# A change to a kernel

A Trainium2 kernel in raw Bass. Each change is traced through the code before it is run; then its result is given, and at the end why.

## The inputs

From the reference program:

~~~python
D_MODEL = 2048
BATCH = 1
SEQ = 512
DEPTH = 2
GRID_W = 64
CTX_LEN = 256
HEAD_DIM = 128
N_Q_HEADS = 12
N_KV_HEADS = 4
GQA_GROUP = N_Q_HEADS // N_KV_HEADS
WINDOW = 128
BLOCK = WINDOW
ATTN_WIDTH = N_Q_HEADS * HEAD_DIM
KV_WIDTH = N_KV_HEADS * HEAD_DIM
FOURIER_WIDTH = D_MODEL - ATTN_WIDTH
FOURIER_GROUPS = 4
FOURIER_GROUP_DIM = FOURIER_WIDTH // FOURIER_GROUPS
MIX0_WIDTH = ATTN_WIDTH + FOURIER_WIDTH
SPLIT0 = (ATTN_WIDTH, ATTN_WIDTH + KV_WIDTH, ATTN_WIDTH + 2 * KV_WIDTH,
          ATTN_WIDTH + 2 * KV_WIDTH + FOURIER_WIDTH)
IN0_WIDTH = ATTN_WIDTH + 2 * KV_WIDTH + FOURIER_WIDTH + MIX0_WIDTH
POOL_WINDOWS = (2, 4, 8, 16)
POOL_GROUPS = len(POOL_WINDOWS)
POOL_WIDTH = D_MODEL
POOL_GROUP_DIM = POOL_WIDTH // POOL_GROUPS
IN1_WIDTH = 2 * POOL_WIDTH
ROPE_BASE = 10000.0
ROPE_PAIRS_PER_AXIS = HEAD_DIM // 4
RMS_EPS = 1e-6
kernel_name = "hybrid_swa_fourier_pool_prefix_dit"
_drawn_inputs = setup_inputs
def setup_inputs(seed: int = 0) -> dict:
    key = jax.random.key(seed)
    ks = jax.random.split(key, 20)
    D = D_MODEL
    nrm = jax.random.normal
    f32 = jnp.float32
    return {
        "x": nrm(ks[0], (BATCH, SEQ, D), f32),
        "c": nrm(ks[1], (BATCH, D), f32),
        "ctx": nrm(ks[2], (BATCH, CTX_LEN, D), f32),
        "c_ctx": nrm(ks[3], (D,), f32),
        "l0_norm": 1.0 + 0.1 * nrm(ks[4], (D,), f32),
        "l0_w_mod": nrm(ks[5], (D, 3 * D), f32) * (0.5 * D ** -0.5),
        "l0_b_mod": 0.02 * nrm(ks[6], (3 * D,), f32),
        "l0_w_in": nrm(ks[7], (D, IN0_WIDTH), f32) * D ** -0.5,
        "l0_sink": nrm(ks[8], (N_Q_HEADS,), f32),
        "l0_w_f": nrm(ks[9], (FOURIER_GROUPS, FOURIER_GROUP_DIM, FOURIER_GROUP_DIM), f32) * FOURIER_GROUP_DIM ** -0.5,
        "l0_w_out": nrm(ks[10], (MIX0_WIDTH, D), f32) * MIX0_WIDTH ** -0.5,
        "l1_norm": 1.0 + 0.1 * nrm(ks[11], (D,), f32),
        "l1_w_mod": nrm(ks[12], (D, 3 * D), f32) * (0.5 * D ** -0.5),
        "l1_b_mod": 0.02 * nrm(ks[13], (3 * D,), f32),
        "l1_w_in": nrm(ks[14], (D, IN1_WIDTH), f32) * D ** -0.5,
        "l1_w_grp": nrm(ks[15], (POOL_GROUPS, POOL_GROUP_DIM, POOL_GROUP_DIM), f32) * POOL_GROUP_DIM ** -0.5,
        "l1_scale": 1.0 + 0.1 * nrm(ks[16], (POOL_WIDTH,), f32),
        "l1_w_out": nrm(ks[17], (POOL_WIDTH, D), f32) * POOL_WIDTH ** -0.5,
        "final_norm": 1.0 + 0.1 * nrm(ks[18], (D,), f32),
    }
def setup_inputs(seed=0):
    import zlib
    import numpy as np
    out = dict(_drawn_inputs(seed))
    spreads = {}
    factors = {'ctx': 4.68,
     'l0_norm': 4.558,
     'l0_b_mod': 7.149,
     'l0_sink': 8.0,
     'l1_b_mod': 4.23,
     'l1_scale': 15.145,
     'l1_norm': 3.361}
    for name, (base, spread) in spreads.items():
        noise = np.random.default_rng([zlib.crc32(name.encode()), seed]).standard_normal(out[name].shape)
        drawn = base * np.exp(spread * noise) if base else spread * noise
        out[name] = __import__('jax').numpy.asarray(drawn.astype(out[name].dtype))
    for name, factor in factors.items():
        out[name] = (out[name] * factor).astype(out[name].dtype)
    return out
~~~

## The kernel

This version passes the check below. Parts that the changes do not touch are left out, as marked.

~~~python
from contextlib import ExitStack
import numpy as np
import concourse.bass as bass
from concourse import mybir
P = 128
D = 2048
SEQ = 512
CTX = 256
KT = D // P
GROUP = 4
COLS = GROUP * P
HALVES = KT // 2
HEADS, KV_HEADS = 12, 4
GQA = HEADS // KV_HEADS
BLOCKS = SEQ // P
CTX_TILES = CTX // P
STEPS = BLOCKS * GQA
FG = 4
POOL_WINDOWS = (16, 8, 4, 2)
PAD = 8
WIDE = SEQ + 2 * PAD
SCALE = float(P) ** -0.5
EPS = 1e-6
MASKED = -1.0e30
RAW_SLOTS = 4
# ... lines 26 to 34 stand in the diff
POOL_BANKS = (UPPER, LOWER, UPPER, LOWER)
M_V, M_F, M_Q, M_Z, M_O, M_U, M_O1, M_END = starts(1, 1, 3, 4, 4, 1, 2)
H_X, H_MIX0, H_L1, H_MIX1 = starts(2 * KT, KT, KT)
# ... lines 38 to 42 left out
V_C, V_BM0, V_BMB, V_G0, V_G1, V_GF, V_LS, V_SINK, V_ID, V_END = starts(
    2 * KT, 4 * KT, 4 * KT, KT, KT, KT, KT, HEADS, 2)
# ... lines 45 to 52 left out
        self.eng, self.sem, self.base, self.n = eng, sem, 0, 0
    def link(self, ins):
        self.n += 1
        ins.then_inc(self.sem, 1)
        self.eng.wait_ge(self.sem, self.base + self.n)
    def loop(self, i, per, first=0):
        self.before, self.per = self.n, per
# ... lines 60 to 65 left out
def score_width(k):
    first, end = block_tiles(k // GQA)
    return (end - first) * P + CTX + 1
# ... lines 69 to 84 stand in the diff
            return scope.enter_context(nc.sbuf_tensor(name, shape, dt))
        def sem(name):
            return whole.enter_context(nc.semaphore(name))
        raw = sb("raw", [P, RAW_SLOTS, 2, COLS], F32)
        w_hi = sb("w_hi", [P, 2, 2, COLS], F32R)
        w_lo = sb("w_lo", [P, 2, 2, COLS], F32R)
        h_hi = sb("h_hi", [P, KT, SEQ], F32R)
        h_lo = sb("h_lo", [P, KT, SEQ], F32R)
        main = sb("main", [P, KT, SEQ], F32)
        tmp = sb("tmp", [P, 2, WIDE], F32)
        scratch = sb("scratch", [P, SEQ], F32)
# ... lines 96 to 103 stand in the diff
        modv = sb("modv", [P, 4, KT], F32)
        gain = sb("gain", [P, 3, KT], F32)
        edges = sb("edges", [P, GROUP, 2, PAD], F32)
        stat = sb("stat", [P, 4, 2], F32)
        zbias = sb("zbias", [P, 2, GROUP], F32)
        modchunk = sb("modchunk", [P, 2, D // 2], F32)
        cond_row = sb("cond_row", [P, D], F32)
        rope = sb("rope", [P, 2, SEQ], F32)
# ... lines 112 to 118 left out
                hc_hi = sb("hc_hi", [P, KT, CTX], F32R, z)
                hc_lo = sb("hc_lo", [P, KT, CTX], F32R, z)
# ... lines 121 to 134 left out
                v_hi = sb("v_hi", [P, BLOCKS + CTX_TILES, P], F32R, z)
# ... lines 136 to 143 left out
        def kv_part(at, shape):
            n = int(np.prod(shape))
            view = kvmem[:, at:at + n]
            return view if len(shape) == 1 else view.rearrange("p (a b) -> p a b", a=shape[0])
        k_keys, k_values, k_kc, k_vc, k_rope, _ = starts(*[n * KV_HEADS for n in (SEQ, SEQ, CTX, CTX)], 2 * SEQ)
        keys = kv_part(k_keys, [KV_HEADS, SEQ])
        values = kv_part(k_values, [BLOCKS, KV_HEADS * P])
        keys_c = kv_part(k_kc, [KV_HEADS, CTX])
        values_c = kv_part(k_vc, [CTX_TILES, KV_HEADS * P])
        probs_cols = 5 * P + 1
# ... lines 154 to 159 stand in the diff
        rstd_c = kv_part(k_kc + SEQ, [CTX])
        mod_rows = kvmem[:, k_vc:k_vc + COLS]
        cond_cols = kv_part(k_vc + COLS, [KT, 32])
# ... lines 163 to 172 stand in the diff
            tiles, j = score_width(k) // P, k % GQA
            return (dst[:, 0:tiles, j * P:(j + 1) * P],
                    ps_flat[:, 6 * 512:6 * 512 + tiles * P].rearrange("p (t q) -> p t q", q=P))
# ... lines 176 to 188 stand in the diff
        cond_row_landed, cond_row_tanh = sem("cond_row_landed"), sem("cond_row_tanh")
        cond_row_ready = sem("cond_row_ready")
        squared, sq_summed, sq_added = sem("squared"), sem("sq_summed"), sem("sq_added")
        ssum_done, var_ready, rstd_ready = sem("ssum_done"), sem("var_ready"), sem("rstd_ready")
        hi_ready, lo_ready, weights_used = sem("hi_ready"), sem("lo_ready"), sem("weights_used")
        tile_ready, split_hi, split_done = sem("tile_ready"), sem("split_hi"), sem("split_done")
        bank_done, bank_free = sem("bank_done"), sem("bank_free")
        cbank_done, cbank_free = sem("cbank_done"), sem("cbank_free")
# ... lines 197 to 201 left out
        scores_done, negmax_ready = sem("scores_done"), sem("negmax_ready")
# ... lines 203 to 210 left out
        z_ready = sem("z_ready")
        tok_summed, tok_ready, root_ready = sem("tok_summed"), sem("tok_ready"), sem("root_ready")
# ... lines 213 to 233 stand in the diff
            sp.wait_ge(stored, 16 * (KT - len(LATE_POOL_TILES)))
        @block.gpsimd
# ... lines 236 to 247 stand in the diff
                for j in range(2):
                    pool.wait_ge(acc_step, q * 2 + (j - 1))
                    load(modb[q * 2 + j], j)
            for k, t in enumerate(LATE_POOL_TILES):
# ... lines 252 to 254 left out
                nc.gpsimd.tensor_tensor(main[:, t], main[:, t], rstd[:], ALU.mult).then_inc(pool_out, 1)
                pool.wait_ge(pool_out, k + 1)
                pool.dma_start(outT[t], main[:, t]).then_inc(pool_stored, 16)
            pool.wait_ge(pool_stored, 16 * len(LATE_POOL_TILES))
# ... lines 259 to 275 stand in the diff
            def split(index, x, dst, bias=None):
                act.wait_ge(tile_ready, index + 1 - (KT if index >= H_L1 else 0))
                if bias is None:
                    ins = nc.scalar.copy(dst, x)
                else:
                    ins = nc.scalar.activation(dst, x, ACT.Identity, bias=bias)
                ins.then_inc(split_hi, 1)
            def group(n, b, evac=None, ctx_banks=None, side=None, grp=0):
                for s in range(HALVES - 1):
                    hi(n, s + 2, grp=grp)
                    if side:
                        side(s)
                if evac:
                    for m in range(GROUP):
                        act.wait_ge(bank_done, b * GROUP + m + 1)
                        nc.scalar.copy(evac(m), ps[:, BANKS[b][m]]).then_inc(bank_free, 1)
                else:
                    act.wait_ge(bank_done, (b + 1) * GROUP)
                if ctx_banks:
# ... lines 295 to 339 stand in the diff
                    act.wait_ge(roped, free)
                act.wait_ge(bank_free, b * GROUP + k % GROUP + 1)
# ... lines 342 to 352 left out
            def piece(dst, src):
                nc.scalar.activation(dst, src, ACT.Identity).then_inc(piece_hi, 1)
            def keys_and_first_queries(i):
# ... lines 356 to 362 stand in the diff
            act.dma_start(dft_tok[:], dft_tok_in).then_inc(fft_landed, 16)
            def copy_mixers(s):
# ... lines 365 to 394 left out
            def tanh_bank(b, ready, m):
                act.wait_ge(bank_done, b * GROUP + (m + 1))
                act.wait_ge(tile_ready, ready + (m - 1))
                nc.scalar.activation(tmp[:, m % 2, 0:SEQ], ps[:, m], ACT.Tanh, scale=0.5).then_inc(tanh_done, 1)
            def residual_squares(b, added, t0):
                for m in range(GROUP):
                    act.wait_ge(bank_free, b * GROUP + (m + 1))
                    act.wait_ge(sq_added, added + (m + 1))
# ... lines 403 to 414 stand in the diff
                        if last and 2 * s < EARLY:
                            split(H_MIX0 + 2 * s, main[:, 2 * s], h_hi[:, 2 * s])
                            split(H_MIX0 + 2 * s + 1, main[:, 2 * s + 1], h_hi[:, 2 * s + 1])
# ... lines 418 to 530 left out
            nc.scalar.copy(rstd[:], ps[:, ROOT_BANKS[1]]).then_inc(root_copied, 1)
        @block.vector
        def _(dve):
            chain = Chain(dve, own)
# ... lines 535 to 541 stand in the diff
                dve.wait_ge(chunk_landed[half], (cg * GROUP + (j // 2 + 1)) * 16)
                nc.vector.tensor_tensor_reduce(
                    out=modchunk[:, half], in0=modchunk[:, half], in1=cond_row[:, half * (D // 2):(half + 1) * (D // 2)],
                    scale=0.5, scalar=0.0, op0=ALU.mult, op1=ALU.add,
                    accum_out=modacc[:, half, j // 2:j // 2 + 1]).then_inc(acc_step, 1)
# ... lines 547 to 565 left out
            def variance(k, sums, dst, n):
                if k > 2:
                    dve.wait_ge(ssum_done, k - 2)
                if k > 1:
                    dve.wait_ge(var_ready, k - 1)
                chain.link(nc.vector.tensor_scalar(scratch[:, 0:n], sums, 1.0 / D, EPS, ALU.mult, ALU.add))
                nc.vector.reciprocal(dst, scratch[:, 0:n]).then_inc(var_ready, 1)
            def normed(x, dst, g, r):
                nc.vector.scalar_tensor_tensor(out=dst, in0=x, scalar=g, in1=r, op0=ALU.mult,
                                               op1=ALU.mult).then_inc(tile_ready, 1)
            def split(index, x, hi_part, dst, shift=None):
                dve.wait_ge(split_hi, index + 1)
                h = hi_part.bitcast(F32)
                if shift is None:
                    ins = nc.vector.tensor_tensor(dst, x, h, ALU.subtract)
                else:
                    ins = nc.vector.scalar_tensor_tensor(out=dst, in0=x, scalar=shift, in1=h, op0=ALU.add,
                                                         op1=ALU.subtract)
                ins.then_inc(split_done, 1)
# ... lines 585 to 614 left out
            def gate_mix(b, done, t0, buf):
                for m in range(GROUP):
                    dve.wait_ge(tanh_done, done + (m + 1))
                    t = tmp[:, m % 2, 0:SEQ]
                    nc.vector.scalar_tensor_tensor(out=t, in0=t, scalar=1.0, in1=ps[:, m], op0=ALU.add,
                                                   op1=ALU.mult).then_inc(bank_free, 1)
                    dve.wait_ge(bank_free, b * GROUP + (m + 1))
                    nc.vector.scalar_tensor_tensor(out=buf[:, t0 + m], in0=buf[:, t0 + m], scalar=0.5, in1=t,
# ... lines 623 to 630 stand in the diff
                                                      op0=ALU.add, op1=ALU.mult))
            chain.link(nc.vector.tensor_scalar(cond[:], cond[:], 0.5, None, ALU.mult))
            nc.vector.tensor_copy(cond_cols[:, :, 0:2], cond[:]).then_inc(cond_ready, 1)
# ... lines 634 to 665 stand in the diff
                    nc.vector.tensor_copy(keys_c[:, m], ps[:, 4 + m // 2, (m % 2) * CTX:(m % 2 + 1) * CTX]
                                          ).then_inc(cbank_free, 1)
            def finish_values():
                for m in range(CTX_TILES):
                    dve.wait_ge(cbank_done, GROUP + m + 1)
# ... lines 671 to 677 left out
            def fourier_beside(s):
# ... lines 679 to 682 left out
                if 0 <= g < FG:
                    dve.wait_ge(odd_ready, g + 1)
# ... lines 685 to 693 stand in the diff
            fold(0)
            fold(1)
            group(G_Q, M_Q, side=fourier_beside)
            group(G_Q + 1, M_Q + 1, side=rotate_beside(GROUP, lambda m: main[:, GROUP + m]))
            def piece(count, dst, src, hi_part):
                dve.wait_ge(piece_hi, count)
                nc.vector.tensor_tensor(dst, src, hi_part.bitcast(F32), ALU.subtract).then_inc(piece_ready, 1)
# ... lines 701 to 709 left out
            def attention(i, first=False, last=False):
                for k in range(STEPS + 2):
                    par = k % 2
                    if k in BLOCK_SLOTS:
                        n = BLOCK_SLOTS.index(k)
                        dve.wait_ge(pv_done, i * BLOCKS + (n + 1))
                        nc.vector.tensor_scalar(main[:, bass.ds(i * GQA + FG, GQA), n * P:(n + 1) * P],
                                                ps[:, 7, P:512].rearrange("p (j q) -> p j q", j=GQA),
                                                1.0, None, ALU.mult).then_inc(y_done, 1)
                    if k < STEPS:
                        width = score_width(k)
                        dve.wait_ge(scores_done, i * STEPS + (k + 1))
                        chain.link(nc.vector.tensor_reduce(stat[:, 0, par:par + 1], ps_flat[:, S_END - width:S_END],
# ... lines 723 to 729 stand in the diff
                        s = UNIT_SLOTS.index(k)
                        lo(i + G_Z, s + 2)
# ... lines 732 to 842 left out
            for i in range(1, GROUP):
                group(G_U + i, None, lambda: normed_banks(i), side=pool_beside(i - 1))
            def bias_job(g, j):
                for r in range(2):
# ... lines 847 to 853 stand in the diff
                        ins = nc.vector.scalar_tensor_tensor(out=bias_acc[g % 2], in0=raw[:, j % RAW_SLOTS, r],
                                                             scalar=shift, in1=bias_acc[g % 2],
                                                             op0=ALU.mult, op1=ALU.add)
# ... lines 857 to 928 left out
        def _(pe):
            def mm(out, lhsT, rhs, start, stop):
                return nc.tensor.matmul(out, lhsT, rhs, start=start, stop=stop, skip_group_check=True)
# ... lines 932 to 935 left out
            def unit_bank(s, m, bank):
                for r in range(2):
                    kt, cols = 2 * s + r, slice(m * P, (m + 1) * P)
                    ins = three(ps[:, bank], w_hi[:, s % 2, r, cols], w_lo[:, s % 2, r, cols],
                                h_hi[:, kt], h_lo[:, kt], kt == 0, kt == KT - 1)
                return ins
            def context_bank(s, m):
                for r in range(2):
                    kt, cols = 2 * s + r, slice(m * P, (m + 1) * P)
                    ins = three(ps[:, 4 + m // 2, (m % 2) * CTX:(m % 2 + 1) * CTX], w_hi[:, s % 2, r, cols],
                                w_lo[:, s % 2, r, cols], hc_hi[:, kt], hc_lo[:, kt], kt == 0 and m % 2 == 0, kt == KT - 1)
                return ins
# ... lines 948 to 961 left out
            def group(n, b, split_base=None, beside=None):
                for s in range(HALVES):
                    if split_base is not None:
                        pe.wait_ge(split_done, split_base + 2 * s + 2)
                    if s == 0:
                        pe.wait_ge(bank_free, (b - 1) * GROUP)
                    for m in range(GROUP):
# ... lines 969 to 1017 stand in the diff
                    if s == 0 and m >= 2:
                        pe.wait_ge(cbank_free, 2 * m - 2)
                    ins = token_bank(s, m, BANKS[B_V][m])
# ... lines 1021 to 1076 left out
            def scores(i, k):
# ... lines 1078 to 1084 left out
                at, window, past = 512 - (end - first) * P, slice(first * P, end * P), slice(SEQ, SEQ + CTX)
                three(ps[:, 4, at:512], qh, ql, k_hi[:, window], k_lo[:, window], True, False)
                if n > first:
                    mm(ps[:, 4, at:at + P], identb, masks[:, 0], False, False)
                if end > n + 1:
# ... lines 1090 to 1097 stand in the diff
                    pe.wait_ge(y_done, i * BLOCKS + k // GQA)
# ... lines 1099 to 1215 left out
def stream(w, col_groups):
    parts = [w[:, g * COLS:(g + 1) * COLS].reshape(-1, 2, P, COLS).transpose(0, 2, 1, 3).reshape(-1, P, 2 * COLS)
             for g in col_groups]
    return np.concatenate(parts)
# ... lines 1220 to 1224 left out
    pairs = P // 4
# ... lines 1226 to 1244 left out
    edges = np.ones((GROUP, 2, PAD))
    for g, w in enumerate(POOL_WINDOWS):
        for e, first in enumerate((0, SEQ - PAD)):
# ... lines 1248 to 1256 left out
def layouts(x, c, ctx, c_ctx, l0_norm, l0_w_mod, l0_b_mod, l0_w_in, l0_sink, l0_w_f, l0_w_out,
# ... lines 1258 to 1261 left out
    out0 = stream(l0_w_out.reshape(KT, P, D)[mixed].reshape(D, D), range(4))
    down = range(GROUP - 1, -1, -1)
    in1 = stream(l1_w_in, down)
    grp = np.concatenate([stream(l1_w_grp[g], [0]) for g in down])
    gate1 = stream(l1_w_in, [GROUP + g for g in down])
# ... lines 1267 to 1274 stand in the diff
        per_partition(l0_norm), per_partition(l1_norm), per_partition(final_norm), per_partition(l1_scale.reshape(GROUP, D // GROUP)[list(down)].reshape(D)), sink,
# ... lines 1276 to 1285 stand in the diff
    import concourse.bacc as bacc
# ... lines 1287 to 1290 left out
    for name, a in {**layouts(**{k: np.asarray(v) for k, v in inputs.items()}), **constants()}.items():
        arrays[f"in_{name}"] = np.ascontiguousarray(a)
        args.append(nc.dram_tensor(f"in_{name}", a.shape, mybir.dt.from_np(a.dtype), kind="ExternalInput").ap())
# ... lines 1294 to 1297 left out
~~~

## The check

Each version is built for the chip and then run in the instruction-level simulator with its race detector on. The run must end, and the outputs must be finite and agree with the reference within bounds. A version can fail by a data race, a semaphore race, a deadlock, NaN or inf, wrong values, a read of memory that it has not written, or a refusal by the build. The simulator fills memory that was never written with NaN and refuses most reads of bytes that still belong to an earlier tile.

## Change 1, to the kernel above

~~~diff
--- before.py
+++ after.py
@@ -26,9 +26,11 @@
 def starts(*sizes):
     return np.cumsum((0,) + sizes).tolist()
 G_K, G_V, G_F, G_Q, G_Z, G_O, G_U, G_GRP, G_Z1, G_O1, G_END = starts(1, 1, 1, 3, 4, 4, 4, 1, 4, 4)
-MODS = 8
-MOD_UNITS = MODS * HALVES
-MOD_ROUNDS = MOD_UNITS // RAW_SLOTS
+PAIRS = KT // 2
+BATCHES = PAIRS * GROUP
+BATCH_SLOTS = 3
+RAW_LANDINGS = len(range(0, BATCHES, BATCH_SLOTS))
+assert RAW_LANDINGS == len(range(1, BATCHES, BATCH_SLOTS))
 B_K, B_V, B_F, B_Q, B_Z, B_O, B_U, B_Z1, B_O1 = starts(1, 1, 1, 3, 4, 4, 4, 4)
 LOWER, UPPER = (0, 1, 2, 3), (4, 5, 6, 7)
 BANKS = ([LOWER, (6, 7, 4, 5), (2, 3, 0, 1), UPPER, LOWER, UPPER] + [LOWER] * 4 + [UPPER, LOWER] * 8)
@@ -69,16 +71,24 @@
 UNIT_SLOTS = (2, 4, 6, 8, 10, 12, 13)
 QUERY_SLOTS = (1, 4, 7)
 JOB_SLOTS = (1, 3, 5, 7, 9, 11, 12, 13)
-BANK_STEPS = (2,) * STEPS + (4, 4)
+BANK_STEPS = (4,) + (2,) * (STEPS - 1) + (3, 3)
 BLOCK_SLOTS = (4, 7, 10, 13)
 LATE_POOL_TILES = (0, 1, 2, 3)
 MIXER_SLOT, FFT_SLOT = 5, 1
+def opening_steps():
+    def lagging(first, lag):
+        return [min(max(0, -(-3 * (t + 1 - first) // 2)), max(0, t + 1 - lag)) for t in range(BATCHES)]
+    x, c = [0] + lagging(10, 6) + [28, 32], [0] + lagging(13, 8) + [28, 32]
+    return [(range(x[t], x[t + 1]), range(c[t], c[t + 1])) for t in range(BATCHES + 2)]
+OPENING = opening_steps()
+TURN_STEPS = [max(4 * p + 5, 7) for p in range(PAIRS)]
+SUM_X_STEP, SUM_C_STEP = 7, 11
 BIAS_BANKS = (0, 4)
 HALF = SEQ // 2
 EVEN_TILES, ODD_TILES = 3, 2
 EVEN_COLS, ODD_COLS = HALF + 1, HALF - 1
 TURN_COLS = EVEN_TILES * EVEN_COLS + ODD_TILES * ODD_COLS
-def build(nc, weights, modb, cond_in, xT, ctxT, vectors, wf, ident_in, identb_in, masks_in, rope_in, dft_tok_in,
+def build(nc, mod0, weights, modb, cond_in, xT, ctxT, vectors, wf, ident_in, identb_in, masks_in, rope_in, dft_tok_in,
           dft_ch_in, edges_in, outT):
     with ExitStack() as whole:
         def sb(name, shape, dt, scope=whole):
@@ -96,8 +106,8 @@
         vec = sb("vec", [P, V_END], F32)
         ones_r = sb("ones_r", [P, P], F32R)
         ones = ones_r[:].bitcast(F32)
-        sink_hi = sb("sink_hi", [P, HEADS, 2], F32R)
-        sink_lo = sb("sink_lo", [P, HEADS, 2], F32R)
+        sink_rows = sb("sink_rows", [P, HEADS, 2], F32R)
+        sink_high = sb("sink_high", [P, HEADS], F32R)
         cond = sb("cond", [P, KT, 2], F32)
         cond_t = sb("cond_t", [P, KT, 2], F32)
         mod0_v = sb("mod0_v", [P, 2, KT, 2], F32)
@@ -154,6 +164,7 @@
         probs = [kv_part(k_rope, [probs_cols]), tmp[:].rearrange("p a n -> p (a n)")[:, 0:probs_cols]]
         ident = kv_part(k_rope + 5 * P + 2, [P])
         identb = kv_part(k_rope + 6 * P + 2, [P // 2]).bitcast(BF16)
+        key_raw = kv_part(k_rope, [2, COLS])
         masks = kv_part(k_rope + 6 * P + 2 + P // 2, [P]).bitcast(BF16).rearrange("p (a n) -> p a n", a=2)
         ctx_t = kv_part(k_keys, [KT, CTX])
         rstd_x = kv_part(k_kc, [SEQ])
@@ -163,10 +174,12 @@
         ssum = ubuf[:, 0, 0:SEQ]
         ps = whole.enter_context(nc.psum_tensor("ps", [P, 8, 512], F32))
         ps_flat = ps[:].rearrange("p b n -> p (b n)")
-        MOD_BANK, TOK_BANK, ROOT_BANKS = 4, 4, (5, 6)
+        ROW_BANKS, TOK_BANK, ROOT_BANKS = (6, 7), 4, (5, 6)
         bias_acc = [ubuf[:, 1, 0:SEQ], ubuf[:, 2, 0:SEQ]]
         zbuf = [ubuf[:, 0, 0:SEQ], ubuf[:, 3, 0:SEQ]]
-        row_tanh = modchunk[:].rearrange("p a n -> p (a n)")
+        row_tanh = tmp[:].rearrange("p a n -> p (a n)")[:, 0:D // 2]
+        mod_units = [raw[:, j] for j in range(RAW_SLOTS)] + [
+            modchunk[:, j].rearrange("p (a n) -> p a n", a=2) for j in range(2)]
         last_squares = [tmp[:, 0, 0:SEQ], tmp[:, 1, 0:SEQ], scratch[:], ubuf[:, 1, 0:SEQ]]
         root_rows, eye = ubuf[:, 2, 0:SEQ], ubuf[:, 3, 0:P]
         def turned_tiles(k, dst):
@@ -176,13 +189,15 @@
         S_END = 6 * 512 - 256 + 1
         raw_landed = [sem(f"raw_landed{i}") for i in range(RAW_SLOTS)]
         chunk_landed = [sem(f"chunk_landed{i}") for i in range(2)]
-        x_landed = sem("x_landed")
+        batch_landed = [sem(f"batch_landed{i}") for i in range(2)]
+        key_landed = sem("key_landed")
+        x_landed = [sem(f"x_landed{i}") for i in range(4)]
         res_landed = sem("res_landed")
         ctx_landed, vec_landed, rope_landed = sem("ctx_landed"), sem("vec_landed"), sem("rope_landed")
         fft_landed, attn_landed, stored = sem("fft_landed"), sem("attn_landed"), sem("stored")
         ones_ready, own = sem("ones_ready"), sem("own")
         cond_tanh, cond_ready = sem("cond_tanh"), sem("cond_ready")
-        mod_used = sem("mod_used")
+        mod_used, mod0_ready, tokens_summed = sem("mod_used"), sem("mod0_ready"), sem("tokens_summed")
         sinks_ready, sinks_hi_ready = sem("sinks_ready"), sem("sinks_hi_ready")
         rows_ready, rows_turned = sem("rows_ready"), sem("rows_turned")
         acc_step, modv_ready = sem("acc_step"), sem("modv_ready")
@@ -213,21 +228,29 @@
         root_spread, root_copied, eye_landed = sem("root_spread"), sem("root_copied"), sem("eye_landed")
         gained, out_ready, pool_out = sem("gained"), sem("out_ready"), sem("pool_out")
         pool_stored = sem("pool_stored")
+        def squares_added(index):
+            return index if index < KT else index - 1
         block = whole.enter_context(nc.Block())
         @block.sync
         def _(sp):
             def load(src, slot):
                 sp.dma_start(raw[:, slot].rearrange("p a n -> p (a n)"), src).then_inc(raw_landed[slot], 16)
+            def load_batch(k):
+                for r in range(2):
+                    slot = 2 * (k % BATCH_SLOTS) + r
+                    landed = raw_landed[slot] if slot < RAW_SLOTS else batch_landed[slot - RAW_SLOTS]
+                    sp.dma_start(mod_units[slot].rearrange("p a n -> p (a n)"), mod0[2 * k + r]).then_inc(landed, 16)
+            for k in range(BATCHES):
+                if k >= BATCH_SLOTS:
+                    sp.wait_ge(mod_used, k + 1 - BATCH_SLOTS)
+                load_batch(k)
             for j in range(RAW_SLOTS):
-                load(weights[j], j)
-            with sp.Fori(1, MOD_ROUNDS + 1) as q:
+                sp.wait_ge(mod_used, BATCHES - 1 + j // 2)
+                load(weights[HALVES + j], j)
+            with sp.Fori(1, (G_END - 1) * HALVES // RAW_SLOTS) as q:
                 for j in range(RAW_SLOTS):
-                    sp.wait_ge(mod_used, q * RAW_SLOTS + (j + 1 - RAW_SLOTS))
-                    load(weights[q * RAW_SLOTS + j], j)
-            with sp.Fori(1, G_END * HALVES // RAW_SLOTS) as q:
-                for j in range(RAW_SLOTS):
-                    sp.wait_ge(lo_ready, q * RAW_SLOTS + (j + 1 - RAW_SLOTS))
-                    load(weights[q * RAW_SLOTS + (j + MOD_UNITS)], j)
+                    sp.wait_ge(lo_ready, q * RAW_SLOTS + (HALVES + j + 1 - RAW_SLOTS))
+                    load(weights[q * RAW_SLOTS + (HALVES + j)], j)
             for t in range(len(LATE_POOL_TILES), KT):
                 sp.wait_ge(out_ready, t + 1 - len(LATE_POOL_TILES))
                 sp.dma_start(outT[t], main[:, t]).then_inc(stored, 16)
@@ -236,12 +259,24 @@
         def _(pool):
             def load(src, slot):
                 pool.dma_start(modchunk[:, slot], src).then_inc(chunk_landed[slot], 16)
+            for q in range(4):
+                pool.dma_start(main[:, 4 * q:4 * q + 4].rearrange("p t n -> p (t n)"), xT[q]).then_inc(x_landed[q], 16)
+            pool.dma_start(ctx_t.rearrange("p t n -> p (t n)"), ctxT).then_inc(ctx_landed, 16)
+            def load_keys(u):
+                if u:
+                    pool.wait_ge(lo_ready, u)
+                pool.dma_start(key_raw.rearrange("p a n -> p (a n)"), weights[u]).then_inc(key_landed, 16)
+            load_keys(0)
             pool.dma_start(cond_row[:], cond_in).then_inc(cond_row_landed, 16)
+            for u in range(1, HALVES):
+                load_keys(u)
+            pool.dma_start(rope[:], rope_in).then_inc(rope_landed, 16)
+            pool.dma_start(edges[:], edges_in).then_inc(rope_landed, 16)
+            pool.wait_ge(lo_ready, HALVES)
             pool.dma_start(ident, ident_in).then_inc(attn_landed, 16)
             pool.dma_start(identb, identb_in).then_inc(attn_landed, 16)
             pool.dma_start(masks, masks_in).then_inc(attn_landed, 16)
-            pool.wait_ge(cond_row_ready, 1)
-            pool.wait_ge(mod_used, MOD_UNITS)
+            pool.wait_ge(mod_used, BATCHES)
             for j in range(2):
                 load(modb[j], j)
             with pool.Fori(1, M_END * HALVES // 2) as q:
@@ -259,17 +294,25 @@
         @block.scalar
         def _(act):
             def hi(n, j, grp=0, free=True):
-                slot = j % RAW_SLOTS
-                act.wait_ge(raw_landed[slot], (n * 2 + (j // RAW_SLOTS + 1 + MOD_ROUNDS)) * 16)
+                if isinstance(n, int) and n == G_K and j < HALVES:
+                    act.wait_ge(key_landed, (j + 1) * 16)
+                    src = key_raw
+                else:
+                    act.wait_ge(raw_landed[j % RAW_SLOTS], (n * 2 + (j // RAW_SLOTS - 1 + RAW_LANDINGS)) * 16)
+                    src = raw[:, j % RAW_SLOTS]
                 if grp is None:
                     act.wait_ge(p_used, 2 * (j - 2) + 2)
                 elif free and j <= HALVES:
                     act.wait_ge(weights_used, (n - grp) * (HALVES - 1) + (j - 1))
-                nc.scalar.copy(w_hi[:, j % 2], raw[:, slot]).then_inc(hi_ready, 1)
-            def square(index, x, n):
-                if index >= 2:
-                    act.wait_ge(sq_summed, index - 1)
-                nc.scalar.activation(tmp[:, index % 2, 0:n], x, ACT.Square).then_inc(squared, 1)
+                nc.scalar.copy(w_hi[:, j % 2], src).then_inc(hi_ready, 1)
+            def square(index):
+                x, dst, n = ((main[:, index], rstd_x, SEQ) if index < KT else
+                             (ctx_t[:, index - KT], rstd_c, CTX))
+                if index % KT:
+                    dst = tmp[:, index % 2, 0:n]
+                if index >= 2 and squares_added(index - 2):
+                    act.wait_ge(sq_summed, squares_added(index - 2))
+                nc.scalar.activation(dst, x, ACT.Square).then_inc(squared, 1)
             def root(k, dst):
                 act.wait_ge(var_ready, k)
                 nc.scalar.activation(dst, dst, ACT.Sqrt).then_inc(rstd_ready, 1)
@@ -295,45 +338,48 @@
                     act.wait_ge(cbank_done, ctx_banks)
                 hi(n, HALVES + 1)
             act.dma_start(vec[:], vectors).then_inc(vec_landed, 16)
-            for q in range(4):
-                part = slice(4 * q, 4 * q + 4)
-                act.dma_start(main[:, part], xT[part].rearrange("t p n -> p t n")).then_inc(x_landed, 16)
-            act.dma_start(ctx_t, ctxT.rearrange("t p n -> p t n")).then_inc(ctx_landed, 16)
-            act.dma_start(rope[:], rope_in).then_inc(rope_landed, 16)
-            act.dma_start(edges[:], edges_in).then_inc(rope_landed, 16)
             act.wait_ge(vec_landed, 16)
             nc.scalar.activation(cond_t[:].rearrange("p t v -> p (t v)"), vec[:, V_C:V_BM0], ACT.Tanh,
                                  scale=0.5).then_inc(cond_tanh, 1)
-            act.wait_ge(cond_row_landed, 16)
-            nc.scalar.activation(row_tanh, cond_row[:], ACT.Tanh, scale=0.5).then_inc(cond_row_tanh, 1)
             act.wait_ge(sinks_ready, 1)
-            nc.scalar.copy(sink_hi[:, :, 0], vec[:, V_SINK:V_ID]).then_inc(sinks_hi_ready, 1)
-            def mod_square(cg, s):
-                if cg not in range(1, 5):
-                    return
-                index = HALVES * (cg - 1) + s
-                if index == 0:
-                    act.wait_ge(x_landed, 64)
-                if index == KT:
+            nc.scalar.copy(sink_high[:], vec[:, V_SINK:V_ID])
+            nc.scalar.copy(sink_rows[0:32, :, 0], vec[0:32, V_SINK:V_ID]).then_inc(sinks_hi_ready, 1)
+            def copy_rows(p):
+                act.wait_ge(mod_used, GROUP * (p + 1))
+                if p:
+                    act.wait_ge(rows_turned, p)
+                nc.scalar.copy(mod_rows, ps[:, ROW_BANKS[p % 2]]).then_inc(rows_ready, 1)
+            def split_pair(p, v):
+                for r in range(2):
+                    t = 2 * p + r
+                    x, dst = ((main[:, t], h_hi[:, t]), (ctx_t[:, t], hc_hi[:, t]))[v]
+                    split(H_X + 4 * p + 2 * v + r, x, dst, mod0_v[:, 0, t, v:v + 1])
+            for index in range(KT):
+                if index % 4 == 0:
+                    act.wait_ge(x_landed[index // 4], 16)
+                square(index)
+            copy_rows(0)
+            root(1, rstd_x)
+            for p in range(PAIRS):
+                hi(G_K, p, free=p >= 2)
+                if p == 0:
+                    copy_rows(1)
+                split_pair(p, 0)
+                if p == 0:
                     act.wait_ge(ctx_landed, 16)
-                if index < KT:
-                    square(index, main[:, index], SEQ)
-                else:
-                    square(index, ctx_t[:, index - KT], CTX)
-            for cg in range(MODS):
-                for s in range(HALVES):
-                    mod_square(cg, s)
-                act.wait_ge(mod_used, (cg + 1) * HALVES)
-                if cg:
-                    act.wait_ge(rows_turned, cg)
-                nc.scalar.copy(mod_rows, ps[:, cg % 2]).then_inc(rows_ready, 1)
-            root(1, rstd_x)
-            root(2, rstd_c)
-            hi(G_K, 0, free=False)
-            hi(G_K, 1, free=False)
-            for t in range(KT):
-                split(H_X + 2 * t, main[:, t], h_hi[:, t], mod0_v[:, 0, t, 0:1])
-                split(H_X + 2 * t + 1, ctx_t[:, t], hc_hi[:, t], mod0_v[:, 0, t, 1:2])
+                    for index in range(KT, 2 * KT):
+                        square(index)
+                    root(2, rstd_c)
+                split_pair(p, 1)
+                if 0 < p < PAIRS - 1:
+                    copy_rows(p + 1)
+                if p in (2, 3):
+                    half = slice((p - 2) * (D // 2), (p - 1) * (D // 2))
+                    if p == 2:
+                        act.wait_ge(cond_row_landed, 16)
+                    else:
+                        act.wait_ge(cond_row_ready, 1)
+                    nc.scalar.activation(row_tanh, cond_row[:, half], ACT.Tanh, scale=0.5).then_inc(cond_row_tanh, 1)
             def swap(k, src, dst, free):
                 b = (B_K, B_Q, B_Q + 1, B_Q + 2)[k // GROUP]
                 if free is not None:
@@ -356,7 +402,12 @@
                 piece(k_hi[:, 0:SEQ], keys[:, i])
                 piece(k_hi[:, SEQ:], keys_c[:, i])
                 piece(q_hi[:, 0], main[:, bass.ds(i * GQA + FG, GQA), 0:P])
-            group(G_K, B_K, lambda m: keys[:, m], ctx_banks=GROUP)
+            hi(G_K, HALVES)
+            for m in range(GROUP):
+                act.wait_ge(bank_done, m + 1)
+                nc.scalar.copy(keys[:, m], ps[:, BANKS[B_K][m]]).then_inc(bank_free, 1)
+            act.wait_ge(cbank_done, GROUP)
+            hi(G_K, HALVES + 1)
             group(G_V, B_V, lambda m: values[:, m], ctx_banks=GROUP + CTX_TILES, side=swap_beside(0, lambda m: keys[:, m]))
             act.dma_start(dft_ch[:], dft_ch_in).then_inc(fft_landed, 16)
             act.dma_start(wf_sb[:], wf.rearrange("g p n -> p g n")).then_inc(fft_landed, 16)
@@ -403,12 +454,12 @@
                     nc.scalar.activation(tmp[:, m % 2, 0:SEQ], main[:, t0 + m], ACT.Square).then_inc(squared, 1)
             def reload_x(q):
                 act.wait_ge(split_done, H_MIX0 + 4 * q + 4)
-                part = slice(4 * q, 4 * q + 4)
-                act.dma_start(main[:, part], xT[part].rearrange("t p n -> p t n")).then_inc(res_landed, 16)
+                act.dma_start(main[:, 4 * q:4 * q + 4].rearrange("p t n -> p (t n)"), xT[q]).then_inc(res_landed, 16)
             def attention(i, first=False, last=False):
-                piece(v_hi[:, 0:BLOCKS], values[:, :, bass.ds(i * P, P)])
-                piece(v_hi[:, BLOCKS:], values_c[:, :, bass.ds(i * P, P)])
                 for k in range(STEPS + 2):
+                    if k == 1:
+                        piece(v_hi[:, 0:BLOCKS], values[:, :, bass.ds(i * P, P)])
+                        piece(v_hi[:, BLOCKS:], values_c[:, :, bass.ds(i * P, P)])
                     if k in UNIT_SLOTS:
                         s = UNIT_SLOTS.index(k)
                         hi(i + G_Z, s + 2)
@@ -535,7 +586,8 @@
             modv_flat = modv[:].rearrange("p a t -> p (a t)")
             def lo(n, j):
                 dve.wait_ge(hi_ready, n * HALVES + (j + 1))
-                nc.vector.tensor_tensor(w_lo[:, j % 2], raw[:, j % RAW_SLOTS], w_hi[:, j % 2].bitcast(F32),
+                src = key_raw if isinstance(n, int) and n == G_K and j < HALVES else raw[:, j % RAW_SLOTS]
+                nc.vector.tensor_tensor(w_lo[:, j % 2], src, w_hi[:, j % 2].bitcast(F32),
                                         ALU.subtract).then_inc(lo_ready, 1)
             def job(cg, j):
                 half = j % 2
@@ -623,8 +675,7 @@
                                                    op0=ALU.mult, op1=ALU.mult).then_inc(tile_ready, 1)
             nc.vector.memset(ones, 1.0).then_inc(ones_ready, 1)
             nc.vector.memset(cond_cols, 0.0)
-            nc.vector.memset(sink_hi[:].bitcast(F32), 0.0)
-            nc.vector.memset(sink_lo[:].bitcast(F32), 0.0)
+            nc.vector.memset(sink_rows[:].bitcast(F32), 0.0)
             dve.wait_ge(cond_tanh, 1)
             c_in = vec[:, V_C:V_BM0].rearrange("p (t v) -> p t v", v=2)
             chain.link(nc.vector.scalar_tensor_tensor(out=cond[:], in0=cond_t[:], scalar=1.0, in1=c_in,
@@ -634,32 +685,58 @@
             sinks = vec[:, V_SINK:V_ID]
             nc.vector.tensor_scalar(sinks, sinks, 1.0 / SCALE, None, ALU.mult).then_inc(sinks_ready, 1)
             dve.wait_ge(sinks_hi_ready, 1)
-            chain.link(nc.vector.tensor_tensor(sink_lo[:, :, 0], sinks, sink_hi[:, :, 0].bitcast(F32), ALU.subtract))
-            dve.wait_ge(cond_row_tanh, 1)
-            nc.vector.scalar_tensor_tensor(out=cond_row[:], in0=row_tanh, scalar=1.0, in1=cond_row[:],
-                                           op0=ALU.add, op1=ALU.mult).then_inc(cond_row_ready, 1)
-            dve.wait_ge(sq_summed, 2 * KT)
-            variance(1, ps[:, 5], rstd_x, SEQ)
-            variance(2, ps[:, 6, 0:CTX], rstd_c, CTX)
-            lo(G_K, 0)
-            lo(G_K, 1)
-            dve.wait_ge(rows_turned, MODS)
-            mod0_flat = mod0_v[:].rearrange("p a t v -> p (a t v)")
-            chain.link(nc.vector.tensor_tensor(mod0_flat, ps[:, MOD_BANK, 0:4 * KT], vec[:, V_BM0:V_BMB], ALU.add))
-            for v in range(2):
-                ins = nc.vector.scalar_tensor_tensor(out=gain[:, v], in0=mod0_v[:, 1, :, v], scalar=1.0,
-                                                     in1=vec[:, V_G0:V_G1], op0=ALU.add, op1=ALU.mult)
-            chain.link(ins)
-            dve.wait_ge(rstd_ready, 2)
-            def normed_pair(t):
-                normed(main[:, t], main[:, t], gain[:, 0, t:t + 1], rstd_x)
-                normed(ctx_t[:, t], ctx_t[:, t], gain[:, 1, t:t + 1], rstd_c)
-            normed_pair(0)
-            for t in range(KT):
-                if t + 1 < KT:
-                    normed_pair(t + 1)
-                split(H_X + 2 * t, main[:, t], h_hi[:, t], h_lo[:, t], mod0_v[:, 0, t, 0:1])
-                split(H_X + 2 * t + 1, ctx_t[:, t], hc_hi[:, t], hc_lo[:, t], mod0_v[:, 0, t, 1:2])
+            low = slice(32, 64)
+            chain.link(nc.vector.tensor_tensor(sink_rows[low, :, 0], sinks[low], sink_high[low].bitcast(F32), ALU.subtract))
+            def add_up(index):
+                if index % KT:
+                    dst, n = (rstd_x, SEQ) if index < KT else (rstd_c, CTX)
+                    dve.wait_ge(squared, index + 1)
+                    if index % KT > 1:
+                        dve.wait_ge(sq_summed, squares_added(index - 1))
+                    nc.vector.tensor_tensor(dst, dst, tmp[:, index % 2, 0:n], ALU.add).then_inc(sq_summed, 1)
+            for index in range(KT):
+                add_up(index)
+            dve.wait_ge(tokens_summed, 1)
+            variance(1, ps[:, 0], rstd_x, SEQ)
+            biases = vec[:, V_BM0:V_BMB].rearrange("p (a t v) -> p a t v", a=2, v=2)
+            def modulation(p):
+                pair = slice(2 * p, 2 * p + 2)
+                dve.wait_ge(rows_turned, p + 1)
+                nc.vector.tensor_tensor(mod0_v[:, :, pair], ps[:, ROW_BANKS[p % 2], 0:2 * GROUP].rearrange(
+                    "p (a t v) -> p a t v", a=2, v=2), biases[:, :, pair], ALU.add).then_inc(mod0_ready, 1)
+                dve.wait_ge(mod0_ready, p + 1)
+                for v in range(2):
+                    ins = nc.vector.scalar_tensor_tensor(out=gain[:, v, pair], in0=mod0_v[:, 1, pair, v], scalar=1.0,
+                                                         in1=vec[:, V_G0 + 2 * p:V_G0 + 2 * p + 2], op0=ALU.add,
+                                                         op1=ALU.mult)
+                chain.link(ins)
+            def split_pair(p, v):
+                x, rstd_v, hi_part, lo_part = ((main, rstd_x, h_hi, h_lo), (ctx_t, rstd_c, hc_hi, hc_lo))[v]
+                for t in (2 * p, 2 * p + 1):
+                    normed(x[:, t], x[:, t], gain[:, v, t:t + 1], rstd_v)
+                if v == 0:
+                    lo(G_K, p)
+                for r in range(2):
+                    t = 2 * p + r
+                    split(H_X + 4 * p + 2 * v + r, x[:, t], hi_part[:, t], lo_part[:, t], mod0_v[:, 0, t, v:v + 1])
+            for p in range(PAIRS):
+                modulation(p)
+                if p == 0:
+                    dve.wait_ge(rstd_ready, 1)
+                split_pair(p, 0)
+                if p == 0:
+                    for index in range(KT, 2 * KT):
+                        add_up(index)
+                    dve.wait_ge(tokens_summed, 2)
+                    variance(2, ps[:, 5, 0:CTX], rstd_c, CTX)
+                    dve.wait_ge(rstd_ready, 2)
+                split_pair(p, 1)
+                if p in (2, 3):
+                    half = slice((p - 2) * (D // 2), (p - 1) * (D // 2))
+                    dve.wait_ge(cond_row_tanh, p - 1)
+                    nc.vector.scalar_tensor_tensor(out=cond_row[:, half], in0=row_tanh, scalar=1.0,
+                                                   in1=cond_row[:, half], op0=ALU.add,
+                                                   op1=ALU.mult).then_inc(cond_row_ready, 1)
             def finish_keys():
                 for m in range(GROUP):
                     dve.wait_ge(cbank_done, 2 * (m // 2) + 2)
@@ -685,9 +762,11 @@
                     even, odd = ps[:, 2 + g % 2, 1:HALF], tmp[:, g % 2, 0:ODD_COLS]
                     nc.vector.tensor_tensor(main[:, g, 1:HALF], even, odd, ALU.subtract)
                     nc.vector.tensor_tensor(main[:, g, SEQ - 1:HALF:-1], even, odd, ALU.add).then_inc(fft_free, 1)
-            group(G_K, None, finish_keys)
+            lo(G_K, HALVES)
+            finish_keys()
+            lo(G_K, HALVES + 1)
             dve.wait_ge(rope_landed, 32)
-            dve.wait_ge(cond_row_ready, 1)
+            dve.wait_ge(cond_row_ready, 2)
             group(G_V, M_V, finish_values, side=rotate_beside(0, lambda m: keys[:, m]))
             group(G_F, M_F)
             nc.vector.memset(folded[:, :, 1, 0:1], 0.0)
@@ -723,7 +802,7 @@
                                                            AX.X, ALU.max))
                         nc.vector.tensor_scalar(stat[:, 1, par:par + 1], stat[:, 0, par:par + 1], -SCALE, None,
                                                 ALU.mult).then_inc(negmax_ready, 1)
-                    if k == 0:
+                    if k == 1:
                         piece(i * PIECES + 4, v_lo[:, 0:BLOCKS], values[:, :, bass.ds(i * P, P)], v_hi[:, 0:BLOCKS])
                         piece(i * PIECES + 5, v_lo[:, BLOCKS:], values_c[:, :, bass.ds(i * P, P)], v_hi[:, BLOCKS:])
                     if k in UNIT_SLOTS:
@@ -847,7 +926,7 @@
                     kt = 2 * j + r
                     if r == 0:
                         dve.wait_ge(raw_landed[j % RAW_SLOTS],
-                                    ((G_Z1 + g) * 2 + j // RAW_SLOTS + 1 + MOD_ROUNDS) * 16)
+                                    ((G_Z1 + g) * 2 + j // RAW_SLOTS - 1 + RAW_LANDINGS) * 16)
                     shift = modv[:, 1, kt:kt + 1]
                     if kt:
                         dve.wait_ge(bias_step, g * KT + kt)
@@ -969,49 +1048,65 @@
                         unit(n, s, m, BANKS[b][m])
                     if beside:
                         beside(s)
-            def mod_square(cg, s):
-                if cg not in range(1, 5):
-                    return
-                index = HALVES * (cg - 1) + s
-                t, bank, n = (index, 5, SEQ) if index < KT else (index - KT, 6, CTX)
-                pe.wait_ge(squared, index + 1)
-                mm(ps[:, bank, 0:n], ones, tmp[:, index % 2, 0:n], t == 0, t == KT - 1).then_inc(sq_summed, 1)
-            def turn_rows(cg):
-                pe.wait_ge(rows_ready, cg + 1)
+            def sum_tokens(index, bank, squares, n):
+                pe.wait_ge(sq_summed, squares_added(index))
+                mm(ps[:, bank, 0:n], ones, squares, True, True).then_inc(tokens_summed, 1)
+            def turn_rows(p):
+                pe.wait_ge(rows_ready, p + 1)
                 for m in range(GROUP):
-                    at = (cg * GROUP + m) * 2
-                    ins = mm(ps[:, MOD_BANK, at:at + 2], mod_rows[:, m * P:(m + 1) * P],
+                    ins = mm(ps[:, ROW_BANKS[p % 2], 2 * m:2 * m + 2], mod_rows[:, m * P:(m + 1) * P],
                              vec[:, V_ID:V_END], m == 0, True)
                 ins.then_inc(rows_turned, 1)
+            def modulate(k):
+                p, b = divmod(k, GROUP)
+                if b == 0 and p >= 2:
+                    pe.wait_ge(mod0_ready, p - 1)
+                for i in range(GROUP):
+                    slot = 2 * (k % BATCH_SLOTS) + i // 2
+                    if i % 2 == 0:
+                        landed = raw_landed[slot] if slot < RAW_SLOTS else batch_landed[slot - RAW_SLOTS]
+                        pe.wait_ge(landed, (k // BATCH_SLOTS + 1) * 16)
+                    ins = mm(ps[32 * i:32 * i + 32, ROW_BANKS[p % 2]], cond_cols[:, GROUP * b + i],
+                             mod_units[slot][:, i % 2], b == 0, b == GROUP - 1)
+                ins.then_inc(mod_used, 1)
+            def key_chunk(index):
+                u, m = divmod(index, GROUP)
+                if m == 0:
+                    pe.wait_ge(lo_ready, u + 1)
+                    pe.wait_ge(split_done, 4 * u + 2)
+                if index == 0:
+                    pe.wait_ge(var_ready, 1)
+                ins = unit_bank(u, m, BANKS[B_K][m])
+                if u == HALVES - 1:
+                    ins.then_inc(bank_done, 1)
+            def context_chunk(index):
+                u, m = divmod(index, GROUP)
+                if m == 0:
+                    pe.wait_ge(split_done, 4 * u + 4)
+                if index == 0:
+                    pe.wait_ge(var_ready, 2)
+                ins = context_bank(u, m)
+                if u == HALVES - 1:
+                    ins.then_inc(cbank_done, 1)
+                elif m == GROUP - 1:
+                    ins.then_inc(weights_used, 1)
             pe.wait_ge(ones_ready, 1)
             pe.wait_ge(cond_ready, 1)
-            for cg in range(MODS):
-                for s in range(HALVES):
-                    unit_index = cg * HALVES + s
-                    pe.wait_ge(raw_landed[unit_index % RAW_SLOTS], (unit_index // RAW_SLOTS + 1) * 16)
-                    for r in range(2):
-                        kt = 2 * s + r
-                        part = slice(32 * (kt % 4), 32 * (kt % 4) + 32)
-                        ins = mm(ps[part, cg % 2], cond_cols[:, kt], raw[:, unit_index % RAW_SLOTS, r],
-                                 kt < 4, kt >= KT - 4)
-                    ins.then_inc(mod_used, 1)
-                    mod_square(cg, s)
-                    if s == 1 and cg:
-                        turn_rows(cg - 1)
-            turn_rows(MODS - 1)
-            for s in range(HALVES):
-                pe.wait_ge(split_done, 4 * s + 4)
-                for m in range(GROUP):
-                    if m == 0:
-                        pe.wait_ge(lo_ready, s + 1)
-                    ins = unit_bank(s, m, BANKS[B_K][m])
-                    if s == HALVES - 1:
-                        ins.then_inc(bank_done, 1)
-                    ins = context_bank(s, m)
-                    if s == HALVES - 1:
-                        ins.then_inc(cbank_done, 1)
-                    elif m == GROUP - 1:
-                        ins.then_inc(weights_used, 1)
+            for k, (key_part, context_part) in enumerate(OPENING):
+                if k < BATCHES:
+                    modulate(k)
+                if k == SUM_X_STEP:
+                    sum_tokens(KT - 1, 0, rstd_x, SEQ)
+                if k == SUM_C_STEP:
+                    sum_tokens(2 * KT - 1, 5, rstd_c, CTX)
+                if k in TURN_STEPS and k < BATCHES:
+                    turn_rows(TURN_STEPS.index(k))
+                for index in key_part:
+                    key_chunk(index)
+                if k == BATCHES:
+                    turn_rows(PAIRS - 1)
+                for index in context_part:
+                    context_chunk(index)
             for s in range(HALVES):
                 pe.wait_ge(lo_ready, G_V * HALVES + s + 1)
                 for m in range(GROUP):
@@ -1090,8 +1185,7 @@
                     mm(ps[:, 4, 512 - P:512], identb, masks[:, 1], False, True)
                 three(ps[:, 5, 0:CTX], qh, ql, k_hi[:, past], k_lo[:, past], True, True)
                 head = i * GQA + j
-                mm(ps[:, 5, CTX:CTX + 2], ones_r[:], sink_hi[:, head], False, False)
-                mm(ps[:, 5, CTX:CTX + 2], ones_r[:], sink_lo[:, head], False, True).then_inc(scores_done, 1)
+                mm(ps[:, 5, CTX:CTX + 2], ones_r[:], sink_rows[:, head], False, True).then_inc(scores_done, 1)
             def turn(i, k):
                 pe.wait_ge(probs_ready, i * STEPS + (k + 1))
                 if k and k % GQA == 0:
@@ -1267,8 +1361,9 @@
     out1 = stream(l1_w_out.reshape(GROUP, D // GROUP, D)[list(down)].reshape(D, D), range(4))
     cond = np.stack([per_partition(c[0]), per_partition(c_ctx)], axis=2).reshape(P, -1)
     b0 = per_partition(l0_b_mod)
+    pairs = [np.concatenate([np.arange(2 * p * P, 2 * (p + 1) * P) + a * D for a in range(2)]) for p in range(PAIRS)]
     sink = np.zeros((P, HEADS), np.float32)
-    sink[0] = l0_sink
+    sink[[0, 32]] = l0_sink
     unit_rows = np.tile(np.eye(32, 2, dtype=np.float32), (4, 1))
     vectors = np.concatenate([
         cond, np.repeat(b0[:, 0:2 * KT], 2, axis=1), b0[:, 2 * KT:], per_partition(l1_b_mod),
@@ -1276,10 +1371,12 @@
         unit_rows,
     ], axis=1)
     return {
-        "weights": np.concatenate([stream(l0_w_mod, range(8)), in0, out0, in1, grp, gate1, out1]),
+        "mod0": np.concatenate([stream(l0_w_mod[:, pair], [0]) for pair in pairs]),
+        "weights": np.concatenate([in0, out0, in1, grp, gate1, out1]),
         "modb": np.concatenate([rows(l0_w_mod[:, 2 * D:]), rows(l1_w_mod)]),
         "cond": np.broadcast_to(c[0], (P, D)),
-        "xT": x[0].T.reshape(KT, P, SEQ), "ctxT": ctx[0].T.reshape(KT, P, CTX),
+        "xT": x[0].T.reshape(4, 4, P, SEQ).transpose(0, 2, 1, 3).reshape(4, P, 4 * SEQ),
+        "ctxT": ctx[0].T.reshape(KT, P, CTX).transpose(1, 0, 2).reshape(P, KT * CTX),
         "vectors": vectors, "wf": l0_w_f,
     }
 def kernel(**inputs):
~~~

### Trace

1. Hunks in order.
- Constants: BATCHES = 8*4 = 32 and RAW_LANDINGS = 11 replace MOD_UNITS.
- Schedule: BANK_STEPS altered; new OPENING, TURN_STEPS, SUM_X_STEP and SUM_C_STEP; new argument mod0.
- Buffers: sink_hi/sink_lo become sink_rows/sink_high; key_raw views kvmem at k_rope; ROW_BANKS is 6, 7; row_tanh moves to tmp; mod_units is four raw slots plus modchunk.
- Semaphores: batch_landed, key_landed, four x_landed, mod0_ready, tokens_summed.
- SP queue: loads mod0 in batches, then weights from unit 8 on.
- Pool queue: loads x, ctx, key units, cond_row, rope, then masks and modb.
- ACT: hi reads key_raw for the key group; squares go to rstd_x/rstd_c or tmp; copy_rows and split_pair are interleaved; v pieces move to k == 1.
- DVE: squares are summed here; modulation and splits run per pair.
- PE: one stepped opening replaces the modulation loop and the key loop.
- Host: mod0, sink rows 0 and 32, flattened xT and ctxT.

2. Sinks. `sink_rows` is memset on DVE before `sinks_ready`. ACT then writes rows 0..31, and DVE writes rows 32..63 after `sinks_hi_ready`. Both SBUF inputs of the subtract start at partition 32. Only rows 0 and 32 are nonzero, so the ones product gives high plus remainder. The values are right.

3. Squares. square(0) writes rstd_x; square(1) and square(2) fill tmp 1 and 0 unheld; square(3) waits `sq_summed` 1, which is add_up(1), the reader of tmp 1. The middle trip square(9) waits 7, and square(17) waits squares_added(15) = 15. add_up makes 15 increments for x and 15 for ctx; sum_tokens(31) waits 30. Each tmp reuse is held by `act.wait_ge(sq_summed, squares_added(index - 2))`.

4. Mod batches. Batch k uses slots 2*(k%3) and the next. Batch 3 waits mod_used 1, batch 31 waits 29. PE waits (k//3+1)*16: 16 for k = 0, 96 for k = 15, 176 for k = 31. Slots 0..3 each end at 11 landings, matching RAW_LANDINGS. The next weights wait for j = 0 is 2 + 11 - 1 = 12 landings at hi's j = 8 (j//4 - 1 + 11 = 12). The counts agree.

5. Row banks. Pair p accumulates in bank 6 or 7. ACT copies after mod_used 4(p+1), PE turns after rows_ready p+1, DVE reads after rows_turned p+1, and pair p+2 starts only after `pe.wait_ge(mod0_ready, p - 1)`. Can pair 2 overwrite pair 0? Its p-1 = 1 is the read of pair 0, so it cannot. sum_tokens uses banks 0 and 5, and the first key and context chunks wait var_ready 1 and 2.

6. OPENING by hand. After the leading 0, element t of the x list is min(ceil(1.5*(t-9)), t-5), and of the c list min(ceil(1.5*(t-12)), t-7), both clamped at 0.
- x: t=10 gives 2, 11: 3, 12: 5, 13: 6, 14: 8, 15: 9, 31: 26, then 28, 32.
- c: t=13 gives 2, 14: 3, 15: 5, 16: 6, 31: 24, then 28, 32.

Hence key chunks by step: 10 has 0,1; 11 has 2; 12 has 3,4; 13 has 5; 14 has 6,7; 15 has 8. Context chunks: 13 has 0,1; 14 has 2; 15 has 3,4. The last step, 33, holds 28..31 in both.

7. Does each turn precede its chunks? TURN_STEPS are 7, 9, 13, 17, 21, 25, 29, 33. Key chunk 4 (u=1) is at step 12, chunk 8 at 15, chunk 12 at 18, chunk 16 at 22, chunk 28 at 33. Pair 7 is turned at step 32 by `if k == BATCHES`. No chunk precedes its turn.

8. Weight slots. w_hi and w_lo hold two units, at j % 2, so unit 2 overwrites unit 0. ACT issues `hi(G_K, p, free=p >= 2)`; for p = 2 it executes `act.wait_ge(weights_used, (n - grp) * (HALVES - 1) + (j - 1))`, which is 0 + 1 = 1. The increment comes from context_chunk: `elif m == GROUP - 1: ins.then_inc(weights_used, 1)`, first at index 3 (u = 0, m = 3). By step 6 that chunk is issued in step 15.

9. Is that chunk ahead of unit 2's need on PE? In step 15 the loop runs `for index in key_part: key_chunk(index)` before `for index in context_part: context_chunk(index)`. key_part is range(8, 9). key_chunk(8) has u = 2, m = 0, so it executes `pe.wait_ge(lo_ready, u + 1)`, that is 3. The third lo_ready comes from DVE's lo(G_K, 2), which waits hi_ready 3. The third hi_ready comes from ACT's hi(G_K, 2), stopped at weights_used 1. Context chunk 3 stands behind key chunk 8 in the PE's program. The circle is PE → DVE → ACT → PE.

10. Could another increment open it? The printed formulas make weights_used an exact count: the key group gives u = 0..6, seven increments, and group 1's `hi` calls for j = 2 to 8 wait 7 + (j - 1). An early extra increment would have to precede step 15 on PE, and the opening printed in full has none. lo_ready is likewise raised by lo alone, with DVE's first three calls being the key units. The removed loop interleaved the context bank of a unit before the next unit's first chunk, so it met no such order.

11. Does anything stop the run before step 15? ACT reaches the p = 2 hi after copy_rows(0), copy_rows(1), the ctx squares, split_pair(0), split_pair(1) and copy_rows(2). The last waits mod_used 12 (step 11) and rows_turned 2 (step 9), so PE's turn at step 13 is fed. sum_tokens for ctx at step 11 needs 30 sums, which ACT and DVE finish after split_pair(0, 0). That pair rests on the turn at step 7 and variance 1 on the sum at step 7, both issued ahead. Context chunk 0 at step 13 needs split_done 4, available from pair 0. Key chunks 4..7 need lo_ready 2 and split_done 6, available from pair 1. PE therefore arrives at key chunk 8.

12. Loads on Pool: load_keys(2) waits lo_ready 2 before refilling key_raw, protecting DVE's read of unit 1; unit 3 would wait lo_ready 3. ident waits lo_ready 8, so it does not land on key_raw before DVE's last read of it. No race shows before the stop.

13. Build side: cond_cols against 32-partition outputs keeps its former form, row_tanh needs 1024 of tmp's 1056 columns, and sink storage falls from 192 to 144 bytes per partition. No refusal shows on the printed lines.

14. Weighing: the wait circle of step 9 depends on no timing and is met in the opening, before any output. The forecast is a deadlock, with PE held at key chunk 8 for lo_ready 3 and ACT held for weights_used 1.

Verdict before the run: it deadlocks (chance of passing: 4 in 100).

### Result

The version deadlocked.

~~~text
DeadlockException: Deadlock detected!
simulate(): machine quiescent with 22 timeline(s) still parked — deadlock:
  core 0 I-107: parked on SemWait { wait: SyncWait { sync_type: semaphore, id: 124, ant_name: Some("mod_used"), wait_mode: sem_ge_imm, wait_value: Some(17), wait_reg: None }, receive_overhead_ns: 0 }
  core 0 I-2118: parked on SemWait { wait: SyncWait { sync_type: semaphore, id: 142, ant_name: Some("hi_ready"), wait_mode: sem_ge_imm, wait_value: Some(3), wait_reg: None }, receive_overhead_ns: 7 }
  core 0 I-239: parked on SemWait { wait: SyncWait { sync_type: semaphore, id: 143, ant_name: Some("lo_ready"), wait_mode: sem_ge_imm, wait_value: Some(3), wait_reg: None }, receive_overhead_ns: 8 }
[cut]
~~~

## Trying a fix

Steps 8 to 10 of the trace found this: in the printed part of the cut message, I-239 is parked on `lo_ready` 3 and I-2118 on `hi_ready` 3, as key chunk 8 precedes context chunk 3. A repair can issue chunk 3 earlier; `lagging(13, 8)` sets its step.

~~~diff
--- before.py
+++ after.py
@@ -79,5 +79,5 @@
     def lagging(first, lag):
         return [min(max(0, -(-3 * (t + 1 - first) // 2)), max(0, t + 1 - lag)) for t in range(BATCHES)]
-    x, c = [0] + lagging(10, 6) + [28, 32], [0] + lagging(13, 8) + [28, 32]
+    x, c = [0] + lagging(10, 6) + [28, 32], [0] + lagging(12, 8) + [28, 32]
     return [(range(x[t], x[t + 1]), range(c[t], c[t + 1])) for t in range(BATCHES + 2)]
 OPENING = opening_steps()
~~~

Context chunks 0 and 1 move to step 12, 2 to step 13, 3 and 4 to step 14, ahead of key chunk 8 at step 15. Later unit starts, key chunks 12 to 28, also follow the context chunk that frees their slot. The context sum at step 11 and turns at 9, 13 and 17 still precede their users. The main risk is a fault in left-out later phases that the deadlock hid, such as sum counts or attention order. Chance of passing: 82 in 100.

The patched version passed the check.

The pass confirms that issuing context chunk 3 ahead of key chunk 8 removes the deadlock, and that no later fault fails the check; the patched version was not run on a chip. It cures the fault. Context chunks 0 to 12 go one step earlier, later ones keep their steps, and the two staggered streams remain. Delaying the key stream through `lagging(10, 6)` was another place to mend.

## Why change 1 failed

The rule comes from `w_hi` and `w_lo`, which hold two units each: a unit's last context chunk must precede the first key chunk of the next unit but one. The removed loop kept this by issuing all key and context chunks of a unit before those of the next unit. A chip would hang as well, since the Trainium skill's page "Debugging Trainium Hangs" lists unsatisfiable semaphore waits as a cause.

The trace in hindsight. Steps 6, 8 and 9 decided it, and they hold. `mod_used` 17 in the message fits a PE stopped after sixteen batches, as step 11 led to expect, so PE did get as far as step 15. The printed lines name no engine and show no wait on `weights_used`, and `load_keys(3)` on the Pool queue also waits for `lo_ready` 3; that the circle is the one of step 9 rests on the printed code and on the passing patch. Step 10's count rests partly on left-out lines of the later groups, but those cannot run before the opening ends. The failing run stopped too early to test the later code; the patched version ran through it and passed.

To carry over. When a change reorders two chunk streams on one in-order engine, list for each reused double-buffered slot the chunk that releases it and the first chunk that needs its refill, and check that the releasing chunk is issued first.
